# A change to a kernel

A Trainium2 kernel in raw Bass for eight cores. Each change is traced through the code before it is run; then its result is given, and at the end why.

## The inputs

From the reference program:

~~~python
D_MODEL = 1024
BATCH = 4
SEQ = 8192
DEPTH = 1
RET_HEADS = 4
RET_DK = 128
RET_DV = 256
RET_CHUNK = 128
SWA_HEADS = 8
SWA_KV_HEADS = 2
SWA_DH = 64
WINDOW = 128
D_FF = 4 * D_MODEL
EPS = 1e-6
RET_QK = RET_HEADS * RET_DK
RET_V = RET_HEADS * RET_DV
SWA_Q = SWA_HEADS * SWA_DH
SWA_KV = SWA_KV_HEADS * SWA_DH
IN_SPLITS = (RET_QK, RET_QK, RET_V, RET_V, SWA_Q, SWA_KV, SWA_KV, D_MODEL, D_MODEL)
D_IN = sum(IN_SPLITS)
SPLIT_IDX = tuple(int(i) for i in np.cumsum(IN_SPLITS)[:-1])
def setup_inputs(seed: int = 0) -> dict:
    key = jax.random.key(seed)
    ks = jax.random.split(key, 13)
    f32 = jnp.float32
    def dense(k, fan_in, fan_out):
        return jax.random.normal(k, (DEPTH, fan_in, fan_out), f32) * (fan_in ** -0.5)
    def gain(k):
        return 1.0 + 0.02 * jax.random.normal(k, (DEPTH, D_MODEL), f32)
    return {
        "x": jax.random.normal(ks[0], (BATCH, SEQ, D_MODEL), f32),
        "pre_mix_norm": gain(ks[1]),
        "w_in": dense(ks[2], D_MODEL, D_IN),
        "w_ret_out": dense(ks[3], RET_V, D_MODEL),
        "w_swa_out": dense(ks[4], SWA_Q, D_MODEL),
        "w_out": dense(ks[5], D_MODEL, D_MODEL),
        "sinks": 0.5 * jax.random.normal(ks[6], (DEPTH, SWA_HEADS), f32),
        "post_mix_norm": gain(ks[7]),
        "pre_mlp_norm": gain(ks[8]),
        "w_up": dense(ks[9], D_MODEL, D_FF),
        "w_down": dense(ks[10], D_FF, D_MODEL),
        "post_mlp_norm": gain(ks[11]),
    }
~~~

## The kernel

This version passes the check below. Parts that the changes do not touch are left out, as marked.

~~~python
import numpy as np
import ml_dtypes
import concourse.bass as bass
import concourse.mybir as mybir
from concourse.bass_utils import run_bass_kernel_spmd
F32 = mybir.dt.float32
BF16 = mybir.dt.bfloat16
ALU = mybir.AluOpType
AF = mybir.ActivationFunctionType
D = 1024
EPS = 1e-6
NT = 32
NP = 32
NI = NT + NP
NG = NT // 4
NGC = NT // 2
QR, KR, VR, GR, QS, KS, VS = 0, 512, 1024, 2048, 3072, 3584, 3712
def _consts(first_half):
    H = 4
    C = 128
    lg = np.log(1.0 - np.exp2(-5.0 - np.arange(H, dtype=np.float64)))
    i = np.arange(C, dtype=np.float64)
    dk = 128.0 ** -0.5
    diff = i[None, :] - i[:, None]
    DT = np.zeros((C, H, C))
    for h in range(H):
        DT[:, h, :] = np.where(diff >= 0, np.exp(lg[h] * np.where(diff >= 0, diff, 0.0)), 0.0) * dk
    GQ = np.zeros((C, H, C))
    for h in range(H):
        GQ[:, h, :] = np.exp(lg[h] * (i + 1.0))[None, :]
    KD = np.zeros((C, H, C))
    for h in range(H):
        KD[:, h, :] = (np.exp(lg[h] * (C - 1.0 - i)) * dk)[:, None]
    cd = [float(np.exp(lg[h] * C)) for h in range(H)]
    Hq = 8
    slopes = np.exp2(-8.0 / Hq * np.arange(1, Hq + 1, dtype=np.float64))
    E = np.zeros((2, 2, C, 4, C))
    for g in range(2):
        for r in range(4):
            sl = slopes[g * 4 + r]
            dist = i[None, :] - i[:, None]
            E[g, 1, :, r, :] = np.where(dist >= 0, np.exp(-sl * np.where(dist >= 0, dist, 0.0)), 0.0)
            dist = i[None, :] + 128.0 - i[:, None]
            E[g, 0, :, r, :] = np.where(dist < 128, np.exp(-sl * np.where(dist < 128, dist, 0.0)), 0.0)
    E0 = E[:, 0].copy()
    if first_half:
        E0[:] = 0.0
    ident = np.eye(128, dtype=np.float32).astype(ml_dtypes.bfloat16)
    return dict(
        c_dt=DT.reshape(C, 512).astype(np.float32),
        c_gq=GQ.reshape(C, 512).astype(np.float32),
        c_kd=KD.reshape(C, 512).astype(np.float32),
        c_e=np.ascontiguousarray(E.transpose(2, 0, 1, 3, 4)).reshape(C, 4 * 512).astype(np.float32),
        c_e0=np.ascontiguousarray(E0.transpose(1, 0, 2, 3)).reshape(C, 2 * 512).astype(np.float32),
        c_ident=ident,
    ), cd
class Sb:
    def __init__(self, nc):
        self.nc = nc
        self.off = 16384 + 256
        self.n = 0
    def __call__(self, shape, dtype, name):
        nb = 4 if dtype == F32 else 2
        for s in shape[1:]:
# ... lines 65 to 69 left out
        return t
    def ring(self, n, shape, dtype, name):
        return [self(shape, dtype, name) for _ in range(n)]
def build():
    nc = bass.Bass("TRN2", target_bir_lowering=False)
    _, cd = _consts(True)
    Tn = NT * 128
    def din(name, shape, dt=F32):
        return nc.dram_tensor(name, list(shape), dt, kind="ExternalInput").ap()
    x_d = din("x", [Tn, D])
    xp_d = din("xprev", [NP * 128, D])
    w_in_d = din("w_in", [D, 5888])
    w_ro_d = din("w_ret_out", [1024, D])
    w_so_d = din("w_swa_out", [512, D])
    w_o_d = din("w_out", [D, D])
    w_up_d = din("w_up", [D, 4096])
    w_dn_d = din("w_down", [4096, D])
# ... lines 87 to 90 left out
    sinks_d = din("sinks", [1, 8])
    c_dt_d = din("c_dt", [128, 512])
    c_gq_d = din("c_gq", [128, 512])
    c_kd_d = din("c_kd", [128, 512])
    c_e_d = din("c_e", [128, 2048])
    c_e0_d = din("c_e0", [128, 1024])
    c_id_d = din("c_ident", [128, 128], BF16)
    out_d = nc.dram_tensor("out", [Tn, D], F32, kind="ExternalOutput").ap()
    xT_d = nc.dram_tensor("xT_s", [NT, 128, 8 * 128], BF16, kind="Internal").ap()
    retT_d = nc.dram_tensor("retT_s", [NT, 128, 8 * 128], BF16, kind="Internal").ap()
    swaT_d = nc.dram_tensor("swaT_s", [NT, 128, 4 * 128], BF16, kind="Internal").ap()
    sem = nc.alloc_semaphore
    bank = [nc.alloc_psum_tensor("bank%d" % i, [128, 512], F32) for i in range(8)]
    bankh = [b[:].bitcast(BF16) for b in bank]
    sb = Sb(nc)
    ident = sb([128, 128], BF16, "ident")
    epst = sb([128, 1], F32, "eps")
    junk = sb([128, 1024], BF16, "junk")
    base = sb.off
    winA = sb([128, 8, 3840], BF16, "winA")
    gpre = sb([128, D], F32, "gpre")
    c_dt = sb([128, 512], F32, "c_dt")
    c_gq = sb([128, 512], F32, "c_gq")
    c_kd = sb([128, 512], F32, "c_kd")
    c_e = sb([128, 2048], F32, "c_e")
    c_e0 = sb([128, 1024], F32, "c_e0")
    ones64 = sb([128, 64], BF16, "ones64")
    sinkc = sb([128, 512], F32, "sinkc")
    sk8 = sb([128, 8], F32, "sk8")
    S = sb([128, 1024], F32, "S")
    Sbf = sb.ring(2, [128, 1024], BF16, "Sbf")
    xin = sb.ring(4, [128, D], F32, "xin")
    xs = sb.ring(2, [128, D], BF16, "xs")
    xT = sb.ring(3, [128, 8, 128], BF16, "xT")
    qrT = sb.ring(2, [128, 4, 128], BF16, "qrT")
    qdT = sb.ring(2, [128, 4, 128], BF16, "qdT")
    krT = sb.ring(2, [128, 4, 128], BF16, "krT")
    qsT = sb.ring(2, [128, 4, 128], BF16, "qsT")
    ksT = sb.ring(3, [128, 128], BF16, "ksT")
    vs = sb.ring(3, [128, 128], BF16, "vs")
    kdec = sb.ring(2, [128, 512], BF16, "kdec")
    v = sb.ring(2, [128, 1024], BF16, "v")
    sg = sb.ring(2, [128, 1024], F32, "sg")
    PT = sb.ring(2, [128, 4, 128], BF16, "PT")
    on = sb.ring(2, [128, 1024], F32, "on")
    ret = sb.ring(2, [128, 1024], BF16, "ret")
    retT = sb.ring(2, [128, 8, 128], BF16, "retT")
    es = sb.ring(2, [128, 512], F32, "es")
    pT = sb.ring(4, [128, 512], BF16, "pT")
    dn = sb.ring(2, [128, 512], F32, "dn")
    dn2 = sb.ring(2, [128, 512], F32, "dn2")
    swaT = sb.ring(2, [128, 512], BF16, "swaT")
    gst = sb.ring(2, [128, 4, 6], F32, "gnst")
    gmv = sb.ring(2, [128, 4, 2], F32, "gnmv")
    grs = sb.ring(2, [128, 4], F32, "gnrs")
    gnb = sb.ring(2, [128, 4], F32, "gnnb")
    fss = sb.ring(4, [128, 4], F32, "fss")
    frs = sb.ring(4, [128, 4], F32, "frs")
    sb.off = base
    wro = sb([128, 8, 1024], BF16, "wro")
    wso = sb([128, 4, 1024], BF16, "wso")
    wg = sb([128, 8, 2048], BF16, "wg")
    wo = sb([128, 8, 1024], BF16, "wo")
    gpm = sb([128, D], F32, "gpm")
    xTg = sb.ring(2, [128, 8, 512], BF16, "xTg")
# ... lines 156 to 166 left out
    sb.off = base
# ... lines 168 to 176 left out
    cxres = sb.ring(2, [128, D], F32, "cxres")
    cxo = sb.ring(2, [128, D], F32, "cxo")
    css = sb.ring(4, [128, 4], F32, "css")
    crs = sb.ring(4, [128, 4], F32, "crs")
    dss = sb.ring(4, [128, 4], F32, "dss")
    drs = sb.ring(4, [128, 4], F32, "drs")
    ld_const = sem("ld_const")
    ld_sk8 = sem("ld_sk8")
    ld_kr, ld_vr, ld_ksvs, ld_qr, ld_gr, ld_qs = [sem("ld_w_" + n) for n in ("kr", "vr", "ksvs", "qr", "gr", "qs")]
    ld_xin = [sem("ld_xin%d" % i) for i in range(4)]
    po_init = sem("po_init")
    ac_sk8 = sem("ac_sk8")
    ve_sink = sem("ve_sink")
# ... lines 190 to 193 left out
        sem(n) for n in ("ac_qr", "ve_qd", "ve_kr", "ac_qs", "ve_ks", "ve_vs", "ve_kd", "ac_v", "ve_v", "ac_g")]
    pe_rs, ve_pt, pe_ss, ac_es, po_p = sem("pe_rs"), sem("ve_pt"), sem("pe_ss"), sem("ac_es"), sem("po_p")
    pe_o, ve_bs, ve_ba, ac_gr, ve_g1, ve_g2, ac_on, ve_ret = [
        sem(n) for n in ("pe_o", "ve_bs", "ve_ba", "ac_gr", "ve_g1", "ve_g2", "ac_on", "ve_ret")]
    pe_kv, ve_S, ac_sb = sem("pe_kv"), sem("ve_S"), sem("ac_sb")
# ... lines 199 to 212 left out
        sem(n) for n in ("ac_bs", "ve_bsum", "ac_brs", "ve_brc", "ve_xo", "po_xo")]
# ... lines 214 to 220 left out
        sem(n) for n in ("ac_css", "ac_crs", "ve_crc", "ve_cxs", "pe_ctr", "ac_cxT")]
    pe_up, ac_rr, po_u, pe_dn = sem("pe_up"), sem("ac_rr"), sem("po_u"), sem("pe_dn")
    ac_ds, ve_dsum, ac_drs, ve_drc, ve_co, po_co = [
        sem(n) for n in ("ac_ds", "ve_dsum", "ac_drs", "ve_drc", "ve_co", "po_co")]
# ... lines 225 to 237 left out
        e.wait_ge(pe_z, 2 * NT)
        e.wait_ge(ac_brs, NT)
        e.wait_ge(ve_xo, 2 * NT)
        e.wait_ge(po_xo, NT)
        for i in range(2):
            e.wait_ge(st_x1[i], 16 * (NT // 2))
    def pe_first(pe):
        pe.wait_ge(ld_const, 16 * 7)
        pe.wait_ge(po_init, 4)
        def transposes(b, src, done):
            for k in range(8):
                ins = pe.transpose(out=bankh[b][:, k * 128:(k + 1) * 128], in_=src[:, k * 128:(k + 1) * 128],
                                   identity=ident[:])
            ins.then_inc(done, 1)
        def tr(i):
            pe.wait_ge(ve_xs, i + 1)
            if i >= 1:
                pe.wait_ge(ac_xT, i)
            if i - 1 >= NP:
                pe.wait_ge(ve_qd, i - NP)
            transposes(5, xs[i % 2], pe_tr)
        def tok(i, c0, n, b, off, done):
            for k in range(8):
                ins = pe.matmul(bank[b][:, off:off + n], lhsT=xT[i % 3][:, k, :], rhs=winA[:, k, c0:c0 + n],
                                start=(k == 0), stop=(k == 7))
            if done is not None:
                ins.then_inc(done, 1)
# ... lines 265 to 271 left out
        def proj(i):
            c = i - NP
            pe.wait_ge(ac_xT, i + 1)
            if c >= 0:
                pe.wait_ge(ld_qr, 16 * 8)
                if c >= 2:
                    pe.wait_ge(ve_dn, c - 1)
                feat(i, QR, 4, 5, pe_qr)
                if c >= 3:
                    pe.wait_ge(ve_rT, c - 2)
                elif c >= 1:
                    pe.wait_ge(ve_kr, c)
                feat(i, KR, 4, 6, pe_kr)
                pe.wait_ge(ld_qs, 16 * 32)
                pe.wait_ge(ve_vs, c + 1)
                feat(i, QS, 4, 7, pe_qs)
            if c >= -1:
                pe.wait_ge(ld_ksvs, 16 * 8)
                if c >= 0:
                    pe.wait_ge(ac_qs, c + 1)
                feat(i, KS, 1, 7, None)
                tok(i, VS, 128, 7, 128, pe_ksvs)
            pe.wait_ge(ld_kr, 16 * 8)
            if c >= 1:
                pe.wait_ge(ve_pt, c)
            elif i >= 1:
                pe.wait_ge(ve_kd, i)
            tok(i, KR, 512, 0, 0, pe_krt)
            pe.wait_ge(ld_vr, 16 * 8)
            if c >= 1:
                pe.wait_ge(ac_es, 4 * (c - 1) + 1)
            elif i >= 1:
                pe.wait_ge(ac_v, i)
            tok(i, VR, 512, 1, 0, pe_v)
            if c >= 1:
                pe.wait_ge(ac_es, 4 * (c - 1) + 2)
            elif i >= 2:
                pe.wait_ge(ve_S, 4 * (i - 2) + 2)
            elif i == 1:
                pe.wait_ge(ve_v, 1)
            tok(i, VR + 512, 512, 2, 0, pe_v)
            if c >= 0:
                pe.wait_ge(ld_gr, 16 * 8)
                if c >= 1:
                    pe.wait_ge(ac_es, 4 * (c - 1) + 3)
                else:
                    pe.wait_ge(ve_S, 4 * (i - 2) + 4)
                tok(i, GR, 512, 3, 0, pe_g)
                if c >= 1:
                    pe.wait_ge(ac_es, 4 * (c - 1) + 4)
                tok(i, GR + 512, 512, 4, 0, pe_g)
        def scores(c):
            pe.wait_ge(ve_kr, c + 1)
# ... lines 325 to 329 left out
            for h in range(4):
                ins = pe.matmul(bank[0][:, h * 128:(h + 1) * 128], lhsT=krT[c % 2][:, h, :], rhs=qrT[c % 2][:, h, :],
                                start=True, stop=True)
            ins.then_inc(pe_rs, 1)
            pe.wait_ge(ac_qs, c + 1)
            pe.wait_ge(ve_ks, c + 2)
# ... lines 336 to 375 left out
        def kv(i):
            pe.wait_ge(ve_kd, i + 1)
            pe.wait_ge(ac_v, i + 1)
            pe.wait_ge(ve_v, i + 1)
            for h in range(4):
                if h == 0:
                    if i + 1 < NI:
                        pe.wait_ge(ve_v, i + 2)
                    if i >= NP:
                        pe.wait_ge(ac_es, 4 * (i - NP) + 2)
                if h == 2:
                    if i + 1 >= NP and i + 1 < NI:
                        pe.wait_ge(ac_g, 2 * (i + 1 - NP) + 1)
                    if i >= NP:
                        pe.wait_ge(ac_es, 4 * (i - NP) + 3)
                    if i >= 1:
                        pe.wait_ge(ve_S, 4 * (i - 1) + 4)
                ins = pe.matmul(bank[2 + h // 2][:, (h % 2) * 256:(h % 2 + 1) * 256],
                                lhsT=kdec[i % 2][:, h * 128:(h + 1) * 128], rhs=v[i % 2][:, h * 256:(h + 1) * 256],
                                start=True, stop=True)
                if h % 2 == 1:
                    ins.then_inc(pe_kv, 1)
        def swaout(c):
# ... lines 399 to 408 left out
            for g in range(2):
# ... lines 410 to 412 left out
                for blk in range(2):
                    ins = pe.matmul(bank[5][g * 64:(g + 1) * 64, :], lhsT=ones64[:], rhs=pT[g * 2 + blk][:],
                                    start=(blk == 0), stop=(blk == 1))
            ins.then_inc(pe_sw, 1)
        def ret_tr(c):
            pe.wait_ge(ve_ret, c + 1)
            if c + 2 < NT:
                pe.wait_ge(ve_kr, c + 3)
            else:
                pe.wait_ge(ve_rT, c)
            transposes(6, ret[c % 2], pe_rt)
        tr(0)
        proj(0)
        tr(1)
        for i in range(NI):
            c = i - NP
            if c >= 0:
                scores(c)
            if i + 1 < NI:
# ... lines 432 to 438 left out
                if c >= 1:
                    ret_tr(c - 1)
            else:
                kv(i)
        ret_tr(NT - 1)
    def act_first(act):
        act.wait_ge(po_init, 4)
        act.wait_ge(ld_sk8, 16)
        act.activation(out=sk8[:], in_=sk8[:], func=AF.Exp).then_inc(ac_sk8, 1)
        def norm(i):
            act.wait_ge(ld_xin[i % 4], 16 * (i // 4 + 1))
            if i >= 2:
                act.wait_ge(pe_tr, i - 1)
            act.activation(out=xs[i % 2][:], in_=xin[i % 4][:], func=AF.Square,
                           accum_out=fss[i % 4][:, 0:1]).then_inc(ac_ss, 1)
            act.wait_ge(ac_ss, i + 1)
            act.activation(out=frs[i % 4][:, 0:1], in_=fss[i % 4][:, 0:1], func=AF.Sqrt, scale=1.0 / D,
                           bias=epst[:, 0:1]).then_inc(ac_rs, 1)
        def tr(i):
            act.wait_ge(pe_tr, i + 1)
            c = i - NP
            if c >= 3:
                act.wait_ge(pe_g, 2 * (c - 3) + 2)
            elif i >= 3:
                act.wait_ge(pe_v, 2 * (i - 3) + 2)
            if c >= 3:
                act.wait_ge(st_xT[c % 3], 16 * (c // 3))
            act.copy(out=xT[i % 3][:], in_=bankh[5][:, 0:1024].rearrange("p (k t) -> p k t", k=8)).then_inc(ac_xT, 1)
        def proj(i):
            c = i - NP
            if c >= 0:
                act.wait_ge(pe_qr, c + 1)
                if c >= 2:
                    act.wait_ge(pe_rs, c - 1)
                act.copy(out=qrT[c % 2][:].rearrange("p h t -> p (h t)"), in_=bank[5][:]).then_inc(ac_qr, 1)
                act.wait_ge(pe_qs, c + 1)
                if c >= 2:
                    act.wait_ge(pe_ss, 4 * (c - 1))
                act.copy(out=qsT[c % 2][:].rearrange("p h t -> p (h t)"), in_=bank[7][:]).then_inc(ac_qs, 1)
            act.wait_ge(pe_v, 2 * i + 1)
            if i >= 2:
                act.wait_ge(pe_kv, 2 * (i - 1))
            act.copy(out=v[i % 2][:, 0:512], in_=bank[1][:]).then_inc(ac_v, 1)
            if c >= 0:
                for hf in range(2):
                    act.wait_ge(pe_g, 2 * c + hf + 1)
                    if c >= 2:
                        act.wait_ge(ve_ret, c - 1)
                    act.activation(out=sg[c % 2][:, hf * 512:(hf + 1) * 512], in_=bank[3 + hf][:],
                                   func=AF.Silu).then_inc(ac_g, 1)
# ... lines 489 to 494 left out
        def o_gn(c):
# ... lines 496 to 501 left out
            for h in range(4):
                act.activation(out=on[c % 2][:, h * 256:(h + 1) * 256],
                               in_=bank[h // 2][:, (h % 2) * 256:(h % 2 + 1) * 256], func=AF.Identity,
                               bias=gnb[c % 2][:, h:h + 1], scale=grs[c % 2][:, h:h + 1]).then_inc(ac_on, 1)
        def state(i):
            c = i - NP
            act.wait_ge(ve_S, 4 * i + 4)
            if c >= 1:
                act.wait_ge(pe_o, 2 * c)
            act.copy(out=Sbf[(c + 1) % 2][:], in_=S[:]).then_inc(ac_sb, 1)
        norm(0)
        norm(1)
        tr(0)
        proj(0)
        tr(1)
        for i in range(NI):
            c = i - NP
            if i + 2 < NI:
                norm(i + 2)
            if c >= 0:
# ... lines 522 to 530 left out
    def dve_first(dve):
        dve.wait_ge(ac_sk8, 1)
        for g in range(2):
            for r in range(4):
                dve.tensor_copy(out=sinkc[g * 64:(g + 1) * 64, r * 128:(r + 1) * 128],
                                in_=sk8[g * 64:(g + 1) * 64, g * 4 + r:g * 4 + r + 1].to_broadcast([64, 128])
                                ).then_inc(ve_sink, 1)
        dve.wait_ge(ld_const, 16 * 7)
        dve.wait_ge(po_init, 4)
        def norm(i):
            dve.wait_ge(ac_rs, i + 1)
            dve.reciprocal(out=frs[i % 4][:, 1:2], in_=frs[i % 4][:, 0:1]).then_inc(ve_rc, 1)
            dve.wait_ge(ve_rc, i + 1)
            dve.scalar_tensor_tensor(out=xs[i % 2][:], in0=xin[i % 4][:], scalar=frs[i % 4][:, 1:2], in1=gpre[:],
                                     op0=ALU.mult, op1=ALU.mult).then_inc(ve_xs, 1)
        def proj(i):
            c = i - NP
            if c >= 0:
                dve.wait_ge(ac_qr, c + 1)
                if c >= 2:
                    dve.wait_ge(pe_o, 2 * (c - 1))
                dve.tensor_tensor(out=qdT[c % 2][:].rearrange("p h t -> p (h t)"), in0=bank[5][:], in1=c_gq[:],
                                  op=ALU.mult).then_inc(ve_qd, 1)
                dve.wait_ge(pe_kr, c + 1)
                if c >= 2:
                    dve.wait_ge(pe_rs, c - 1)
                dve.tensor_copy(out=krT[c % 2][:].rearrange("p h t -> p (h t)"), in_=bank[6][:]).then_inc(ve_kr, 1)
            if c >= -1:
                dve.wait_ge(pe_ksvs, c + 2)
                if c >= 2:
                    dve.wait_ge(pe_ss, 4 * (c - 1))
                    dve.wait_ge(pe_sw, c - 1)
                dve.tensor_copy(out=ksT[c % 3][:], in_=bank[7][:, 0:128]).then_inc(ve_ks, 1)
                dve.tensor_copy(out=vs[c % 3][:], in_=bank[7][:, 128:256]).then_inc(ve_vs, 1)
            dve.wait_ge(pe_krt, i + 1)
            if i >= 2:
                dve.wait_ge(pe_kv, 2 * (i - 1))
            dve.tensor_tensor(out=kdec[i % 2][:], in0=bank[0][:], in1=c_kd[:], op=ALU.mult).then_inc(ve_kd, 1)
            dve.wait_ge(pe_v, 2 * i + 2)
            dve.tensor_copy(out=v[i % 2][:, 512:1024], in_=bank[2][:]).then_inc(ve_v, 1)
# ... lines 571 to 576 left out
        def o_gn(c):
# ... lines 578 to 585 left out
            dve.wait_ge(ac_gr, c + 1)
            dve.reciprocal(out=rsd[:], in_=rsd[:]).then_inc(ve_g1, 1)
            dve.wait_ge(ve_g1, c + 1)
            dve.wait_ge(ve_ba, 4 * c + 4)
            dve.scalar_tensor_tensor(out=nb[:], in0=mv[:, :, 0], scalar=-1.0, in1=rsd[:], op0=ALU.mult,
                                     op1=ALU.mult).then_inc(ve_g2, 1)
            dve.wait_ge(ac_on, 4 * c + 4)
            dve.wait_ge(ac_g, 2 * c + 2)
            if c >= 2:
                dve.wait_ge(pe_rt, c - 1)
            dve.tensor_tensor(out=ret[c % 2][:], in0=on[c % 2][:], in1=sg[c % 2][:], op=ALU.mult).then_inc(ve_ret, 1)
        def state(i):
            c = i - NP
            for h in range(4):
                dve.wait_ge(pe_kv, 2 * i + h // 2 + 1)
                if i >= 1:
                    dve.wait_ge(ve_S, 4 * (i - 1) + h + 1)
                if c >= 0:
                    dve.wait_ge(ac_sb, c + 1)
                dve.scalar_tensor_tensor(out=S[:, h * 256:(h + 1) * 256], in0=S[:, h * 256:(h + 1) * 256], scalar=cd[h],
                                         in1=bank[2 + h // 2][:, (h % 2) * 256:(h % 2 + 1) * 256], op0=ALU.mult,
                                         op1=ALU.add).then_inc(ve_S, 1)
        def swaout(c):
            dve.wait_ge(pe_sw, c + 1)
            dve.wait_ge(ve_sink, 8)
            if c >= 2:
                dve.wait_ge(ve_sw, c - 1)
            dve.tensor_tensor(out=dn[c % 2][:], in0=bank[5][:], in1=sinkc[:], op=ALU.add).then_inc(ve_dn, 1)
            dve.wait_ge(ve_dn, c + 1)
            dve.reciprocal(out=dn2[c % 2][:], in_=dn[c % 2][:]).then_inc(ve_d2, 1)
            dve.wait_ge(ve_d2, c + 1)
            if c >= 2:
                dve.wait_ge(st_swaT[c % 2], 16 * (c // 2))
            dve.tensor_tensor(out=swaT[c % 2][:], in0=bank[4][:], in1=dn2[c % 2][:], op=ALU.mult).then_inc(ve_sw, 1)
        def ret_tr(c):
            dve.wait_ge(pe_rt, c + 1)
            if c >= 2:
                dve.wait_ge(st_retT[c % 2], 16 * (c // 2))
            dve.tensor_copy(out=retT[c % 2][:], in_=bankh[6][:, 0:1024].rearrange("p (k t) -> p k t", k=8)
                            ).then_inc(ve_rT, 1)
        norm(0)
        norm(1)
        proj(0)
        for i in range(NI):
            c = i - NP
            if i + 2 < NI:
                norm(i + 2)
            if c >= 0:
                scores(c)
# ... lines 635 to 639 left out
            if c >= 0:
                swaout(c)
                if c >= 1:
                    ret_tr(c - 1)
        ret_tr(NT - 1)
    def pool_first(pool):
        pool.memset(epst[:], EPS).then_inc(po_init, 1)
        for (s, c0, c1) in ((ld_kr, 512, 1024), (ld_vr, 1024, 2048), (ld_ksvs, 3584, 3840), (ld_qr, 0, 512),
                            (ld_gr, 2048, 3072)):
            for k in range(8):
                pool.dma_start(out=winA[:, k, c0:c1], in_=w_in_d[k * 128:(k + 1) * 128, c0:c1]).then_inc(s, 16)
        for k in range(8):
            for t4 in range(4):
                pool.dma_start(
                    out=winA[:, k, 3072 + t4 * 128:3072 + (t4 + 1) * 128].rearrange("p (g d) -> p g d", g=2, d=64),
                    in_=w_in_d[k * 128:(k + 1) * 128, 3072:3584].rearrange("p (g t d) -> p t g d", g=2, t=4, d=64)[:, t4]
                ).then_inc(ld_qs, 16)
        pool.memset(ones64[:], 1.0).then_inc(po_init, 1)
        pool.memset(S[:], 0.0).then_inc(po_init, 1)
        pool.memset(Sbf[0][:], 0.0).then_inc(po_init, 1)
        pool.wait_ge(ld_const, 16 * 7)
        for c in range(NT):
            for j in range(4):
                g, blk = divmod(j, 2)
                pool.wait_ge(ac_es, 4 * c + j + 1)
                if c >= 1:
                    pool.wait_ge(pe_sw, c)
                if blk == 0 and c == 0:
                    ec = c_e0[:, g * 512:(g + 1) * 512]
                else:
                    ec = c_e[:, j * 512:(j + 1) * 512]
                pool.tensor_tensor(out=pT[j][:], in0=es[j % 2][:], in1=ec, op=ALU.mult).then_inc(po_p, 1)
    def sp_first(sp):
        for t_, d_ in ((c_dt, c_dt_d), (c_gq, c_gq_d), (c_kd, c_kd_d), (c_e, c_e_d), (c_e0, c_e0_d), (ident, c_id_d)):
            sp.dma_start(out=t_[:], in_=d_[:, :]).then_inc(ld_const, 16)
        sp.dma_start(out=gpre[:], in_=g_pre_d[0:1, :].partition_broadcast(128)).then_inc(ld_const, 16)
        sp.dma_start(out=sk8[:], in_=sinks_d[0:1, :].partition_broadcast(128)).then_inc(ld_sk8, 16)
        def load(i):
            src = xp_d[i * 128:(i + 1) * 128, :] if i < NP else x_d[(i - NP) * 128:(i - NP + 1) * 128, :]
            if i >= 4:
                sp.wait_ge(ve_xs, i - 3)
            sp.dma_start(out=xin[i % 4][:], in_=src).then_inc(ld_xin[i % 4], 16)
        def stores(i):
            c = i - NP
            if c >= 0:
                sp.wait_ge(ve_sw, c + 1)
                sp.dma_start(out=swaT_d[c], in_=swaT[c % 2][:]).then_inc(st_swaT[c % 2], 16)
                sp.wait_ge(ac_xT, i + 1)
                sp.dma_start(out=xT_d[c], in_=xT[i % 3][:].rearrange("p k t -> p (k t)")).then_inc(st_xT[c % 3], 16)
                if c >= 1:
                    sp.wait_ge(ve_rT, c)
                    sp.dma_start(out=retT_d[c - 1], in_=retT[(c - 1) % 2][:].rearrange("p k t -> p (k t)")
                                 ).then_inc(st_retT[(c - 1) % 2], 16)
        for i in range(3):
            load(i)
        for i in range(NI):
            if i >= 1:
                stores(i - 1)
            if i + 3 < NI:
                load(i + 3)
        stores(NI - 1)
        sp.wait_ge(ve_rT, NT)
        c = NT - 1
        sp.dma_start(out=retT_d[c], in_=retT[c % 2][:].rearrange("p k t -> p (k t)")).then_inc(st_retT[c % 2], 16)
# ... lines 704 to 764 left out
        ss, rs = ssr[c % 4], rsr[c % 4]
# ... lines 766 to 772 left out
        ss, rs = ssr[c % 4], rsr[c % 4]
# ... lines 774 to 776 left out
        dve.reciprocal(out=rs[:, 1:2], in_=rs[:, 0:1]).then_inc(rcd, 1)
# ... lines 778 to 781 left out
    def act_second(act):
        after_first(act)
        def merge(g, dt):
            n = 8 * g + dt
            b = 4 * (dt % 2)
            act.wait_ge(pe_gr, n + 1)
            if n >= 2:
                act.wait_ge(ve_t1, n - 1)
            act.activation(out=sgr[dt % 2][:], in_=bank[b + 2][:], func=AF.Sigmoid).then_inc(ac_sgr, 1)
            act.wait_ge(pe_gs, n + 1)
            if n >= 2:
                act.wait_ge(ve_t2, n - 1)
            act.activation(out=sgs[dt % 2][:], in_=bank[b + 3][:], func=AF.Sigmoid).then_inc(ac_sgs, 1)
        def out(g):
            for cc in range(4):
                post_act(act, 4 * g + cc, 2 * cc, 2 * cc + 1, bss, brs, pe_z, ac_bs, ve_bsum, ac_brs)
        for g in range(NG):
            merge(g, 0)
            merge(g, 1)
            if g >= 1:
                out(g - 1)
            for dt in range(2, 8):
                merge(g, dt)
        out(NG - 1)
    def dve_second(dve):
        after_first(dve)
        dve.wait_ge(ld_gpm, 16)
        def merge(g, dt):
            n = 8 * g + dt
            b = 4 * (dt % 2)
            if n >= 2:
                dve.wait_ge(po_m, n - 1)
            dve.wait_ge(pe_yr, n + 1)
            dve.wait_ge(ac_sgr, n + 1)
            dve.tensor_tensor(out=t1[dt % 2][:], in0=bank[b][:], in1=sgr[dt % 2][:], op=ALU.mult).then_inc(ve_t1, 1)
            dve.wait_ge(pe_ys, n + 1)
            dve.wait_ge(ac_sgs, n + 1)
            dve.tensor_tensor(out=t2[dt % 2][:], in0=bank[b + 1][:], in1=sgs[dt % 2][:], op=ALU.mult).then_inc(ve_t2, 1)
        def out(g):
            for cc in range(4):
                c = 4 * g + cc
                if c >= 2:
                    dve.wait_ge(st_x1[c % 2], 16 * (c // 2))
                post_dve(dve, c, 2 * cc, 2 * cc + 1, bss, brs, gpm, xo[c % 2], ac_bs, ve_bsum, ac_brs, ve_brc, ve_xo)
        for g in range(NG):
            merge(g, 0)
            merge(g, 1)
            if g >= 1:
                out(g - 1)
            for dt in range(2, 8):
                merge(g, dt)
        out(NG - 1)
# ... lines 834 to 872 left out
        sp.dma_start(out=gpm[:], in_=g_pm_d[0:1, :].partition_broadcast(128)).then_inc(ld_gpm, 16)
# ... lines 874 to 978 left out
    def dve_third(dve):
        after_second(dve)
        dve.wait_ge(ld_gc, 32)
        def prep(g):
            for cc in range(2):
                c = 2 * g + cc
                dve.wait_ge(ac_crs, c + 1)
                dve.reciprocal(out=crs[c % 4][:, 1:2], in_=crs[c % 4][:, 0:1]).then_inc(ve_crc, 1)
                dve.wait_ge(ve_crc, c + 1)
                dve.scalar_tensor_tensor(out=cxs[c % 2][:], in0=cxin[c % 2][:], scalar=crs[c % 4][:, 1:2], in1=gpl[:],
                                         op0=ALU.mult, op1=ALU.mult).then_inc(ve_cxs, 1)
        prep(0)
        for g in range(NGC):
            if g + 1 < NGC:
                prep(g + 1)
            for cc in range(2):
                c = 2 * g + cc
                if c >= 2:
                    dve.wait_ge(st_out[c % 2], 16 * (c // 2))
                post_dve(dve, c, 4 + 2 * cc, 5 + 2 * cc, dss, drs, gpml, cxo[c % 2], ac_ds, ve_dsum, ac_drs, ve_drc, ve_co)
    def pool_third(pool):
        after_second(pool)
        for q in range(4):
            for k in range(8):
                pool.dma_start(out=wup[:, k, q * 1024:(q + 1) * 1024],
                               in_=w_up_d[k * 128:(k + 1) * 128, q * 1024:(q + 1) * 1024]).then_inc(ld_wup[q], 16)
        for j in range(8):
            pool.dma_start(out=wdn[:, j * 4:(j + 1) * 4, :],
                           in_=w_dn_d[j * 512:(j + 1) * 512, :].rearrange("(j p) c -> p j c", p=128)
                           ).then_inc(ld_wdn[j // 2], 16)
        for g in range(NGC):
            for ft in range(32):
                n = 32 * g + ft
                pool.wait_ge(ac_rr, n + 1)
                if g >= 1 and ft == 0:
                    pool.wait_ge(pe_dn, 4 * g)
                pool.tensor_tensor(out=uT[:, ft, :], in0=rr[n % 2][:], in1=rr[n % 2][:], op=ALU.mult).then_inc(po_u, 1)
            for cc in range(2):
                c = 2 * g + cc
                pool.wait_ge(ve_co, 2 * c + 2)
                pool.wait_ge(ld_cr[c % 2], 16 * (c // 2 + 1))
                pool.tensor_tensor(out=cxo[c % 2][:], in0=cxo[c % 2][:], in1=cxres[c % 2][:],
                                   op=ALU.add).then_inc(po_co, 1)
    def sp_third(sp):
        after_second(sp)
        sp.dma_start(out=gpl[:], in_=g_pl_d[0:1, :].partition_broadcast(128)).then_inc(ld_gc, 16)
        sp.dma_start(out=gpml[:], in_=g_pml_d[0:1, :].partition_broadcast(128)).then_inc(ld_gc, 16)
        def cx_load(c):
            if c >= 2:
                sp.wait_ge(ve_cxs, c - 1)
            sp.dma_start(out=cxin[c % 2][:], in_=out_d[c * 128:(c + 1) * 128, :]).then_inc(ld_cx[c % 2], 16)
        def cr_load(c):
            if c >= 2:
                sp.wait_ge(po_co, c - 1)
            sp.dma_start(out=cxres[c % 2][:], in_=out_d[c * 128:(c + 1) * 128, :]).then_inc(ld_cr[c % 2], 16)
        cx_load(0)
        cx_load(1)
        for g in range(NGC):
            if g + 1 < NGC:
                cx_load(2 * g + 2)
                cx_load(2 * g + 3)
            cr_load(2 * g)
            cr_load(2 * g + 1)
            for cc in range(2):
                c = 2 * g + cc
                sp.wait_ge(po_co, c + 1)
                sp.wait_ge(ld_cx[c % 2], 16 * (c // 2 + 1))
                sp.dma_start(out=out_d[c * 128:(c + 1) * 128, :], in_=cxo[c % 2][:]).then_inc(st_out[c % 2], 16)
        for i in range(2):
            sp.wait_ge(st_out[i], 16 * (NT // 2))
    with nc.Block() as block:
        @block.tensor
        def _(pe):
            pe_first(pe)
            pe_second(pe)
            pe_third(pe)
        @block.scalar
        def _(act):
            act_first(act)
            act_second(act)
            act_third(act)
        @block.vector
        def _(dve):
            dve_first(dve)
            dve_second(dve)
            dve_third(dve)
        @block.gpsimd
        def _(pool):
            pool_first(pool)
            pool_second(pool)
            pool_third(pool)
        @block.sync
        def _(sp):
            sp_first(sp)
            sp_second(sp)
            sp_third(sp)
    return nc
_W_KEYS = ("w_in", "w_ret_out", "w_swa_out", "w_out", "w_up", "w_down", "pre_mix_norm", "post_mix_norm",
           "pre_mlp_norm", "post_mlp_norm", "sinks")
def make_in_maps(inputs, ncores):
    x = np.asarray(inputs["x"], dtype=np.float32)
    B, Tseq, _ = x.shape
    per_seq = Tseq // (NT * 128)
    assert B * per_seq == ncores
    w = {}
    for k in _W_KEYS:
        a = np.asarray(inputs[k], dtype=np.float32)
        w[k] = np.ascontiguousarray(a[0] if a.ndim == 3 else a.reshape(1, -1))
    cfirst, _ = _consts(True)
    cother, _ = _consts(False)
    maps = []
    for c in range(ncores):
        b, h = divmod(c, per_seq)
        t0 = h * NT * 128
        m = dict(w)
        m["x"] = np.ascontiguousarray(x[b, t0:t0 + NT * 128])
        if h == 0:
            m["xprev"] = np.zeros((NP * 128, D), np.float32)
        else:
            m["xprev"] = np.ascontiguousarray(x[b, t0 - NP * 128:t0])
        m.update(cfirst if h == 0 else cother)
        maps.append(m)
    return maps
def kernel(x, pre_mix_norm, w_in, w_ret_out, w_swa_out, w_out, sinks, post_mix_norm, pre_mlp_norm, w_up, w_down,
           post_mlp_norm):
    inputs = dict(x=x, pre_mix_norm=pre_mix_norm, w_in=w_in, w_ret_out=w_ret_out, w_swa_out=w_swa_out, w_out=w_out,
# ... lines 1105 to 1118 left out
~~~

## The check

Each version is built for the chip and then run in the instruction-level simulator with its race detector on. The run must end, and the outputs must be finite and agree with the reference within bounds. A version can fail by a data race, a semaphore race, a deadlock, NaN or inf, wrong values, a read of memory that it has not written, or a refusal by the build. The simulator fills memory that was never written with NaN and refuses most reads of bytes that still belong to an earlier tile.

## Change 1, to the kernel above

~~~diff
--- before.py
+++ after.py
@@ -10,7 +10,9 @@
 D = 1024
 EPS = 1e-6
 NT = 32
-NP = 32
+NP = 1
+NX = 31
+NGX = (NX + 3) // 4
 NI = NT + NP
 NG = NT // 4
 NGC = NT // 2
@@ -45,6 +47,8 @@
     E0 = E[:, 0].copy()
     if first_half:
         E0[:] = 0.0
+    j = np.arange(NX * C, dtype=np.float64)
+    PD = np.exp(lg[None, :] * (NX * C - 1.0 - j)[:, None]) * dk
     ident = np.eye(128, dtype=np.float32).astype(ml_dtypes.bfloat16)
     return dict(
         c_dt=DT.reshape(C, 512).astype(np.float32),
@@ -53,6 +57,7 @@
         c_e=np.ascontiguousarray(E.transpose(2, 0, 1, 3, 4)).reshape(C, 4 * 512).astype(np.float32),
         c_e0=np.ascontiguousarray(E0.transpose(1, 0, 2, 3)).reshape(C, 2 * 512).astype(np.float32),
         c_ident=ident,
+        c_pd=np.ascontiguousarray(PD.reshape(NX, C, H).transpose(1, 0, 2)).reshape(C, NX * H).astype(np.float32),
     ), cd
 class Sb:
     def __init__(self, nc):
@@ -77,7 +82,7 @@
     def din(name, shape, dt=F32):
         return nc.dram_tensor(name, list(shape), dt, kind="ExternalInput").ap()
     x_d = din("x", [Tn, D])
-    xp_d = din("xprev", [NP * 128, D])
+    xp_d = din("xprev", [(NX + NP) * 128, D])
     w_in_d = din("w_in", [D, 5888])
     w_ro_d = din("w_ret_out", [1024, D])
     w_so_d = din("w_swa_out", [512, D])
@@ -94,6 +99,8 @@
     c_kd_d = din("c_kd", [128, 512])
     c_e_d = din("c_e", [128, 2048])
     c_e0_d = din("c_e0", [128, 1024])
+    gT_d = din("pre_mix_norm_T", [128, 8])
+    c_pd_d = din("c_pd", [128, NX * 4])
     c_id_d = din("c_ident", [128, 128], BF16)
     out_d = nc.dram_tensor("out", [Tn, D], F32, kind="ExternalOutput").ap()
     xT_d = nc.dram_tensor("xT_s", [NT, 128, 8 * 128], BF16, kind="Internal").ap()
@@ -117,11 +124,17 @@
     ones64 = sb([128, 64], BF16, "ones64")
     sinkc = sb([128, 512], F32, "sinkc")
     sk8 = sb([128, 8], F32, "sk8")
-    S = sb([128, 1024], F32, "S")
-    Sbf = sb.ring(2, [128, 1024], BF16, "Sbf")
     xin = sb.ring(4, [128, D], F32, "xin")
     xs = sb.ring(2, [128, D], BF16, "xs")
     xT = sb.ring(3, [128, 8, 128], BF16, "xT")
+    S = sb([128, 1024], F32, "S")
+    gst = sb.ring(2, [128, 4, 6], F32, "gnst")
+    gmv = sb.ring(2, [128, 4, 2], F32, "gnmv")
+    grs = sb.ring(2, [128, 4], F32, "gnrs")
+    gnb = sb.ring(2, [128, 4], F32, "gnnb")
+    fss = sb.ring(4, [128, 4], F32, "fss")
+    frs = sb.ring(4, [128, 4], F32, "frs")
+    shared = sb.off
     qrT = sb.ring(2, [128, 4, 128], BF16, "qrT")
     qdT = sb.ring(2, [128, 4, 128], BF16, "qdT")
     krT = sb.ring(2, [128, 4, 128], BF16, "krT")
@@ -140,12 +153,20 @@
     dn = sb.ring(2, [128, 512], F32, "dn")
     dn2 = sb.ring(2, [128, 512], F32, "dn2")
     swaT = sb.ring(2, [128, 512], BF16, "swaT")
-    gst = sb.ring(2, [128, 4, 6], F32, "gnst")
-    gmv = sb.ring(2, [128, 4, 2], F32, "gnmv")
-    grs = sb.ring(2, [128, 4], F32, "gnrs")
-    gnb = sb.ring(2, [128, 4], F32, "gnnb")
-    fss = sb.ring(4, [128, 4], F32, "fss")
-    frs = sb.ring(4, [128, 4], F32, "frs")
+    Sbf = sb.ring(2, [128, 1024], BF16, "Sbf")
+    sb.off = shared
+    nt = sb([128, 8, 512], F32, "nt")
+    xb = sb.ring(6, [128, 2, D], BF16, "xb")
+    wk = sb([128, 8, 512], BF16, "wk")
+    pxT = sb.ring(2, [128, 8, 128], BF16, "pxT")
+    pkd = sb.ring(8, [128, 512], BF16, "pkd")
+    wkf = sb([128, 8, 512], F32, "wkf")
+    sb.off -= 16384
+    ntb = sb([128, 8, 512], BF16, "ntb")
+    sb.off += 8192
+    gT = sb([128, 8], F32, "gT")
+    c_pd = sb([128, NX * 4], F32, "c_pd")
+    pss = sb.ring(4, [128, 8], F32, "pss")
     sb.off = base
     wro = sb([128, 8, 1024], BF16, "wro")
     wso = sb([128, 4, 1024], BF16, "wso")
@@ -180,6 +201,12 @@
     crs = sb.ring(4, [128, 4], F32, "crs")
     dss = sb.ring(4, [128, 4], F32, "dss")
     drs = sb.ring(4, [128, 4], F32, "drs")
+    ld_ident, ld_gT, ld_wkf = sem("ld_ident"), sem("ld_gT"), sem("ld_wkf")
+    ld_xp = [sem("ld_xp%d" % i) for i in range(6)]
+    ve_wk, pe_ptr, ac_pxT, ac_pss, ve_pms, ve_pr2, ve_prd = [
+        sem(n) for n in ("ve_wk", "pe_ptr", "ac_pxT", "ac_pss", "ve_pms", "ve_pr2", "ve_prd")]
+    pe_pk, ve_pkd, pe_pn, ve_pn, ac_nb, pe_pS, ve_S0 = [
+        sem(n) for n in ("pe_pk", "ve_pkd", "pe_pn", "ve_pn", "ac_nb", "pe_pS", "ve_S0")]
     ld_const = sem("ld_const")
     ld_sk8 = sem("ld_sk8")
     ld_kr, ld_vr, ld_ksvs, ld_qr, ld_gr, ld_qs = [sem("ld_w_" + n) for n in ("kr", "vr", "ksvs", "qr", "gr", "qs")]
@@ -241,9 +268,162 @@
         e.wait_ge(po_xo, NT)
         for i in range(2):
             e.wait_ge(st_x1[i], 16 * (NT // 2))
+    def pe_prefix(pe):
+        pe.wait_ge(ld_ident, 16)
+        def tr(i):
+            pe.wait_ge(ld_xp[i // 2 % 6], 16 * (i // 12 + 1))
+            if i >= 2:
+                pe.wait_ge(ac_pxT, i - 1)
+            for k in range(8):
+                ins = pe.transpose(out=bankh[i % 2][:, k * 128:(k + 1) * 128],
+                                   in_=xb[i // 2 % 6][:, i % 2, k * 128:(k + 1) * 128], identity=ident[:])
+            ins.then_inc(pe_ptr, 1)
+        def keys(i):
+            pe.wait_ge(ac_pxT, i + 1)
+            if i == 0:
+                pe.wait_ge(ve_wk, 8)
+            if i >= 2:
+                pe.wait_ge(ve_pkd, i - 1)
+            for k in range(8):
+                ins = pe.matmul(bank[2 + i % 2][:], lhsT=pxT[i % 2][:, k, :], rhs=wk[:, k, :],
+                                start=(k == 0), stop=(k == 7))
+            ins.then_inc(pe_pk, 1)
+        def outer(gi, ft):
+            n = 8 * gi + ft
+            pe.wait_ge(ve_pkd, min(4 * gi + 4, NX))
+            if n >= 4:
+                pe.wait_ge(ve_pn, n - 3)
+            for i in range(4 * gi, min(4 * gi + 4, NX)):
+                ins = pe.matmul(bank[4 + n % 4][:], lhsT=xb[i // 2 % 6][:, i % 2, ft * 128:(ft + 1) * 128],
+                                rhs=pkd[i % 8][:], start=(i == 4 * gi), stop=(i == min(4 * gi + 3, NX - 1)))
+            ins.then_inc(pe_pn, 1)
+        tr(0)
+        tr(1)
+        for i in range(NX):
+            keys(i)
+            if i + 2 < NX:
+                tr(i + 2)
+            if i >= 4:
+                outer(i // 4 - 1, 2 * (i % 4))
+                outer(i // 4 - 1, 2 * (i % 4) + 1)
+        done = 8 * (NX // 4 - 1) + 2 * (NX % 4)
+        for n in range(done, 8 * NGX):
+            outer(n // 8, n % 8)
+        pe.wait_ge(ld_vr, 16 * 8)
+        pe.wait_ge(ve_pkd, NX)
+        for ft in range(8):
+            pe.wait_ge(ac_nb, ft + 1)
+            for h in range(4):
+                ins = pe.matmul(bank[h][:, 0:256], lhsT=ntb[:, ft, h * 128:(h + 1) * 128],
+                                rhs=winA[:, ft, VR + h * 256:VR + (h + 1) * 256], start=(ft == 0), stop=(ft == 7))
+        ins.then_inc(pe_pS, 1)
+    def act_prefix(act):
+        for i in range(NX):
+            act.wait_ge(ld_xp[i // 2 % 6], 16 * (i // 12 + 1))
+            if i >= 1:
+                act.wait_ge(ac_pss, i)
+            if i >= 4:
+                act.wait_ge(ve_prd, i - 3)
+            act.activation(out=junk[:], in_=xb[i // 2 % 6][:, i % 2, :], func=AF.Square,
+                           accum_out=pss[i % 4][:, 0:1]).then_inc(ac_pss, 1)
+            act.wait_ge(pe_ptr, i + 1)
+            if i >= 2:
+                act.wait_ge(pe_pk, i - 1)
+            act.copy(out=pxT[i % 2][:], in_=bankh[i % 2][:, 0:1024].rearrange("p (k t) -> p k t", k=8)
+                     ).then_inc(ac_pxT, 1)
+        for ft in range(8):
+            act.wait_ge(ve_pn, 8 * (NGX - 1) + ft + 1)
+            act.activation(out=ntb[:, ft, :], in_=nt[:, ft, :], func=AF.Copy, scale=gT[:, ft:ft + 1]).then_inc(ac_nb, 1)
+    def dve_prefix(dve):
+        dve.wait_ge(ld_wkf, 16 * 8)
+        dve.wait_ge(ld_gT, 32)
+        for k in range(8):
+            dve.tensor_scalar(out=wk[:, k, :], in0=wkf[:, k, :], scalar1=gT[:, k:k + 1], scalar2=None,
+                              op0=ALU.mult).then_inc(ve_wk, 1)
+        def keys(i):
+            ss = pss[i % 4]
+            dve.wait_ge(ac_pss, i + 1)
+            if i >= 4:
+                dve.wait_ge(ve_pkd, i - 3)
+            dve.tensor_scalar(out=ss[:, 1:2], in0=ss[:, 0:1], scalar1=1.0 / D, scalar2=EPS, op0=ALU.mult,
+                              op1=ALU.add).then_inc(ve_pms, 1)
+            dve.wait_ge(ve_pms, i + 1)
+            dve.reciprocal(out=ss[:, 2:3], in_=ss[:, 1:2]).then_inc(ve_pr2, 1)
+            dve.wait_ge(ve_pr2, i + 1)
+            dve.tensor_scalar(out=ss[:, 4:8], in0=c_pd[:, 4 * i:4 * i + 4], scalar1=ss[:, 2:3], scalar2=None,
+                              op0=ALU.mult).then_inc(ve_prd, 1)
+            dve.wait_ge(ve_prd, i + 1)
+            dve.wait_ge(pe_pk, i + 1)
+            if i >= 8:
+                dve.wait_ge(pe_pn, 8 * (i // 4 - 1))
+            dve.tensor_tensor(out=pkd[i % 8][:].rearrange("p (h d) -> p h d", h=4),
+                              in0=bank[2 + i % 2][:].rearrange("p (h d) -> p h d", h=4),
+                              in1=ss[:, 4:8].unsqueeze(2).to_broadcast([128, 4, 128]), op=ALU.mult).then_inc(ve_pkd, 1)
+        def outer(gi, ft):
+            n = 8 * gi + ft
+            dve.wait_ge(pe_pn, n + 1)
+            if gi == 0:
+                dve.tensor_copy(out=nt[:, ft, :], in_=bank[4 + n % 4][:]).then_inc(ve_pn, 1)
+            else:
+                dve.wait_ge(ve_pn, n - 7)
+                dve.tensor_tensor(out=nt[:, ft, :], in0=bank[4 + n % 4][:], in1=nt[:, ft, :], op=ALU.add
+                                  ).then_inc(ve_pn, 1)
+        for i in range(NX):
+            keys(i)
+            if i >= 4:
+                outer(i // 4 - 1, 2 * (i % 4))
+                outer(i // 4 - 1, 2 * (i % 4) + 1)
+        done = 8 * (NX // 4 - 1) + 2 * (NX % 4)
+        for n in range(done, 8 * NGX):
+            outer(n // 8, n % 8)
+        dve.wait_ge(pe_pS, 1)
+        for h in range(4):
+            dve.tensor_copy(out=S[:, h * 256:(h + 1) * 256], in_=bank[h][:, 0:256]).then_inc(ve_S0, 1)
+    def pool_prefix(pool):
+        pool.memset(epst[:], EPS).then_inc(po_init, 1)
+        def load(p):
+            if p >= 6:
+                pool.wait_ge(pe_pn, 8 * ((p - 6) // 2 + 1))
+                pool.wait_ge(pe_ptr, min(2 * (p - 6) + 2, NX))
+                pool.wait_ge(ac_pss, min(2 * (p - 6) + 2, NX))
+            n = min(2, NX - 2 * p)
+            pool.dma_start(out=xb[p % 6][:, 0:n, :],
+                           in_=xp_d[p * 256:p * 256 + n * 128, :].rearrange("(c p) d -> p c d", p=128)
+                           ).then_inc(ld_xp[p % 6], 16)
+        def weights(w, c0, c1):
+            for k in range(8):
+                pool.dma_start(out=winA[:, k, c0:c1], in_=w_in_d[k * 128:(k + 1) * 128, c0:c1]).then_inc(w, 16)
+        for p in range(6):
+            load(p)
+        weights(ld_vr, 1024, 2048)
+        load(6)
+        weights(ld_kr, 512, 1024)
+        load(7)
+        weights(ld_ksvs, 3584, 3840)
+        load(8)
+        weights(ld_qr, 0, 512)
+        load(9)
+        for k in range(8):
+            for t4 in range(4):
+                pool.dma_start(
+                    out=winA[:, k, 3072 + t4 * 128:3072 + (t4 + 1) * 128].rearrange("p (g d) -> p g d", g=2, d=64),
+                    in_=w_in_d[k * 128:(k + 1) * 128, 3072:3584].rearrange("p (g t d) -> p t g d", g=2, t=4, d=64)[:, t4]
+                ).then_inc(ld_qs, 16)
+            if k == 3:
+                load(10)
+        load(11)
+        weights(ld_gr, 2048, 3072)
+        for p in range(12, (NX + 1) // 2):
+            load(p)
+    def sp_prefix(sp):
+        sp.dma_start(out=ident[:], in_=c_id_d[:, :]).then_inc(ld_ident, 16)
+        sp.dma_start(out=gT[:], in_=gT_d[:, :]).then_inc(ld_gT, 16)
+        sp.dma_start(out=c_pd[:], in_=c_pd_d[:, :]).then_inc(ld_gT, 16)
+        for k in range(8):
+            sp.dma_start(out=wkf[:, k, :], in_=w_in_d[k * 128:(k + 1) * 128, KR:KR + 512]).then_inc(ld_wkf, 16)
     def pe_first(pe):
-        pe.wait_ge(ld_const, 16 * 7)
-        pe.wait_ge(po_init, 4)
+        pe.wait_ge(ld_const, 16 * 6)
+        pe.wait_ge(po_init, 2)
         def transposes(b, src, done):
             for k in range(8):
                 ins = pe.transpose(out=bankh[b][:, k * 128:(k + 1) * 128], in_=src[:, k * 128:(k + 1) * 128],
@@ -314,8 +494,6 @@
                 pe.wait_ge(ld_gr, 16 * 8)
                 if c >= 1:
                     pe.wait_ge(ac_es, 4 * (c - 1) + 3)
-                else:
-                    pe.wait_ge(ve_S, 4 * (i - 2) + 4)
                 tok(i, GR, 512, 3, 0, pe_g)
                 if c >= 1:
                     pe.wait_ge(ac_es, 4 * (c - 1) + 4)
@@ -421,7 +599,9 @@
             else:
                 pe.wait_ge(ve_rT, c)
             transposes(6, ret[c % 2], pe_rt)
+        pe.wait_ge(ve_pn, 8 * NGX)
         tr(0)
+        pe.wait_ge(ve_S0, 4)
         proj(0)
         tr(1)
         for i in range(NI):
@@ -442,7 +622,7 @@
                 kv(i)
         ret_tr(NT - 1)
     def act_first(act):
-        act.wait_ge(po_init, 4)
+        act.wait_ge(po_init, 2)
         act.wait_ge(ld_sk8, 16)
         act.activation(out=sk8[:], in_=sk8[:], func=AF.Exp).then_inc(ac_sk8, 1)
         def norm(i):
@@ -512,6 +692,7 @@
         norm(0)
         norm(1)
         tr(0)
+        act.wait_ge(pe_pS, 1)
         proj(0)
         tr(1)
         for i in range(NI):
@@ -535,8 +716,8 @@
                 dve.tensor_copy(out=sinkc[g * 64:(g + 1) * 64, r * 128:(r + 1) * 128],
                                 in_=sk8[g * 64:(g + 1) * 64, g * 4 + r:g * 4 + r + 1].to_broadcast([64, 128])
                                 ).then_inc(ve_sink, 1)
-        dve.wait_ge(ld_const, 16 * 7)
-        dve.wait_ge(po_init, 4)
+        dve.wait_ge(ld_const, 16 * 6)
+        dve.wait_ge(po_init, 2)
         def norm(i):
             dve.wait_ge(ac_rs, i + 1)
             dve.reciprocal(out=frs[i % 4][:, 1:2], in_=frs[i % 4][:, 0:1]).then_inc(ve_rc, 1)
@@ -600,6 +781,8 @@
                 dve.wait_ge(pe_kv, 2 * i + h // 2 + 1)
                 if i >= 1:
                     dve.wait_ge(ve_S, 4 * (i - 1) + h + 1)
+                else:
+                    dve.wait_ge(ve_S0, h + 1)
                 if c >= 0:
                     dve.wait_ge(ac_sb, c + 1)
                 dve.scalar_tensor_tensor(out=S[:, h * 256:(h + 1) * 256], in0=S[:, h * 256:(h + 1) * 256], scalar=cd[h],
@@ -625,6 +808,7 @@
                             ).then_inc(ve_rT, 1)
         norm(0)
         norm(1)
+        dve.wait_ge(ac_nb, 8)
         proj(0)
         for i in range(NI):
             c = i - NP
@@ -643,21 +827,10 @@
                     ret_tr(c - 1)
         ret_tr(NT - 1)
     def pool_first(pool):
-        pool.memset(epst[:], EPS).then_inc(po_init, 1)
-        for (s, c0, c1) in ((ld_kr, 512, 1024), (ld_vr, 1024, 2048), (ld_ksvs, 3584, 3840), (ld_qr, 0, 512),
-                            (ld_gr, 2048, 3072)):
-            for k in range(8):
-                pool.dma_start(out=winA[:, k, c0:c1], in_=w_in_d[k * 128:(k + 1) * 128, c0:c1]).then_inc(s, 16)
-        for k in range(8):
-            for t4 in range(4):
-                pool.dma_start(
-                    out=winA[:, k, 3072 + t4 * 128:3072 + (t4 + 1) * 128].rearrange("p (g d) -> p g d", g=2, d=64),
-                    in_=w_in_d[k * 128:(k + 1) * 128, 3072:3584].rearrange("p (g t d) -> p t g d", g=2, t=4, d=64)[:, t4]
-                ).then_inc(ld_qs, 16)
         pool.memset(ones64[:], 1.0).then_inc(po_init, 1)
-        pool.memset(S[:], 0.0).then_inc(po_init, 1)
-        pool.memset(Sbf[0][:], 0.0).then_inc(po_init, 1)
-        pool.wait_ge(ld_const, 16 * 7)
+        pool.wait_ge(ld_const, 16 * 6)
+        pool.wait_ge(pe_pS, 1)
+        pool.wait_ge(ac_nb, 8)
         for c in range(NT):
             for j in range(4):
                 g, blk = divmod(j, 2)
@@ -670,12 +843,12 @@
                     ec = c_e[:, j * 512:(j + 1) * 512]
                 pool.tensor_tensor(out=pT[j][:], in0=es[j % 2][:], in1=ec, op=ALU.mult).then_inc(po_p, 1)
     def sp_first(sp):
-        for t_, d_ in ((c_dt, c_dt_d), (c_gq, c_gq_d), (c_kd, c_kd_d), (c_e, c_e_d), (c_e0, c_e0_d), (ident, c_id_d)):
+        for t_, d_ in ((c_dt, c_dt_d), (c_gq, c_gq_d), (c_kd, c_kd_d), (c_e, c_e_d), (c_e0, c_e0_d)):
             sp.dma_start(out=t_[:], in_=d_[:, :]).then_inc(ld_const, 16)
         sp.dma_start(out=gpre[:], in_=g_pre_d[0:1, :].partition_broadcast(128)).then_inc(ld_const, 16)
         sp.dma_start(out=sk8[:], in_=sinks_d[0:1, :].partition_broadcast(128)).then_inc(ld_sk8, 16)
         def load(i):
-            src = xp_d[i * 128:(i + 1) * 128, :] if i < NP else x_d[(i - NP) * 128:(i - NP + 1) * 128, :]
+            src = xp_d[(NX + i) * 128:(NX + i + 1) * 128, :] if i < NP else x_d[(i - NP) * 128:(i - NP + 1) * 128, :]
             if i >= 4:
                 sp.wait_ge(ve_xs, i - 3)
             sp.dma_start(out=xin[i % 4][:], in_=src).then_inc(ld_xin[i % 4], 16)
@@ -1049,26 +1222,31 @@
     with nc.Block() as block:
         @block.tensor
         def _(pe):
+            pe_prefix(pe)
             pe_first(pe)
             pe_second(pe)
             pe_third(pe)
         @block.scalar
         def _(act):
+            act_prefix(act)
             act_first(act)
             act_second(act)
             act_third(act)
         @block.vector
         def _(dve):
+            dve_prefix(dve)
             dve_first(dve)
             dve_second(dve)
             dve_third(dve)
         @block.gpsimd
         def _(pool):
+            pool_prefix(pool)
             pool_first(pool)
             pool_second(pool)
             pool_third(pool)
         @block.sync
         def _(sp):
+            sp_prefix(sp)
             sp_first(sp)
             sp_second(sp)
             sp_third(sp)
@@ -1084,6 +1262,7 @@
     for k in _W_KEYS:
         a = np.asarray(inputs[k], dtype=np.float32)
         w[k] = np.ascontiguousarray(a[0] if a.ndim == 3 else a.reshape(1, -1))
+    w["pre_mix_norm_T"] = np.ascontiguousarray(w["pre_mix_norm"].reshape(8, 128).T)
     cfirst, _ = _consts(True)
     cother, _ = _consts(False)
     maps = []
@@ -1093,9 +1272,9 @@
         m = dict(w)
         m["x"] = np.ascontiguousarray(x[b, t0:t0 + NT * 128])
         if h == 0:
-            m["xprev"] = np.zeros((NP * 128, D), np.float32)
+            m["xprev"] = np.zeros(((NX + NP) * 128, D), np.float32)
         else:
-            m["xprev"] = np.ascontiguousarray(x[b, t0 - NP * 128:t0])
+            m["xprev"] = np.ascontiguousarray(x[b, t0 - (NX + NP) * 128:t0])
         m.update(cfirst if h == 0 else cother)
         maps.append(m)
     return maps
~~~

### Trace

1. Hunks in order.
 - Constants: `NP = 1`, `NX = 31`, `NGX = 8`; new table `c_pd` [128,124]; `xprev` stays 32 tiles.
 - DRAM inputs: `pre_mix_norm_T` and `c_pd`.
 - SBUF: `gst` to `frs` move up, `S` moves behind `xT`, `Sbf` moves last; a prefix overlay starts at `shared` (`nt`, `xb`, `wk`, `pxT`, `pkd`, `wkf`/`ntb`, `gT`, `c_pd`, `pss`).
 - New semaphores and five prefix functions, using banks 0-1 (transposes), 2-3 (keys), 4-7 (outer products), then 0-3 (state).
 - `ld_const` waits go 7 to 6, `po_init` 4 to 2; memsets of `S` and `Sbf[0]` are removed.
 - One `ve_S` wait before `GR` is removed; `ve_pn`, `ve_S0`, `pe_pS`, `ac_nb` waits are added at the joins.
 - The host adds `pre_mix_norm_T`, and `load` reads rows from `NX + i`.

2. Arithmetic of the new scheme. The old prefix sums decay·k·v, with both k and v carrying the factor rsqrt(ms). Here `pkd` is raw k times `c_pd` times `ss[:, 2:3]`, the reciprocal of ms+EPS, so both factors are taken at once. `outer` gives [feature, 512] = x.T @ pkd; the last matmul contracts features of `ntb` with `winA[:, ft, VR...]`, giving [dk, 256] per head. The gain enters k through `wk` and v through `ntb`; `reshape(8, 128).T` puts g[k*128+p] at [p,k]. The exponent `NX * C - 1 - j` leaves S as it stands after tile 30, and the remaining tile uses `cd` and `c_kd` as before. For h = 0, far tokens underflow to 0, harmlessly. For the first half x is 0, ms is EPS, the reciprocal is 1e6, and 0·1e6 is 0, so no NaN arises.

3. Space. From `shared`, the prefix takes 16384+24576+8192+4096+8192+16384 = 77824, plus about 656. `sb.off -= 16384`, an 8192-byte `ntb`, then `+= 8192` restores the offset. `shared` is near 136300, so the end is near 214800, below the 229376 bytes that the Trainium skill's SBUF page gives as active per partition. The margin exceeds 5 KiB. The refusal test in `__call__` is left out.

4. Pool loads against slot reuse. Pair p uses `xb[p % 6]`, wait value 16*(i//12+1). Pair 15: n = min(2, 31-30) = 1, slot 3, third load, and tile 30 waits 16*3. Does load 6 wait on something that itself needs load 6? It wants `pe_pn` 8, the end of group 0 at PE step i=7, where `tr` has reached tile 9, pair 4: already loaded. Load 8 wants 16, step 11, tile 13, pair 6. Load 14 wants 40, step 23, tile 25, pair 12. Every needed pair precedes in the queue. Transposes, outer products and ACT squares of the old slot are all in the load's waits. The fp32-to-bf16 cast is issued from GpSimd, as the skill's DMA page requires.

5. PE, ACT, DVE steady loop.
 - `tr(i)` overwrites bank i%2 after `ac_pxT` i-1, so tile i-2 is copied out. ACT refills `pxT[i % 2]` after `pe_pk` i-1, tile i-2 consumed.
 - `keys(i)` reuses bank 2+i%2 after `ve_pkd` i-1.
 - DVE refills `pkd[i % 8]`: i=8 waits `pe_pn` 8, i=12 waits 16; i=30 waits 48, group 5, which covers tile 22. The slot's old reader is finished in each case.
 - `outer` n=4 waits `ve_pn` 1, freeing bank 4; DVE adds `nt[:, ft]` after `ve_pn` n-7, the count after operation n-8.
 - First trip: PE step 4 waits `ve_pkd` 4, which DVE `keys(3)` supplies with `pe_pk` 4. Neither engine waits on a later step.
 - `pss`: ACT at i waits `ve_prd` i-3, and DVE rewrites columns 4:8 after `ve_pkd` i-3.

6. Tail. `done` = 8*6 + 2*3 = 54; the loop's last step, i=30, issues n=52 and 53. So 54..63 follow on both engines. Group 7 takes tiles 28-30, waits min(32,31) = 31, and stops at i = 30. Total `pe_pn` = `ve_pn` = 64 = 8*NGX.

7. First use of each small operand. ACT reads `gT` with no `ld_gT` wait: is it ordered? It waits `ve_pn` 57 or more, and DVE passed `ld_gT` 32 before that. `ntb` overlays `wkf`: DVE's reads of `wkf` raise `ve_wk` to 8, PE `keys(0)` waits for that, and `ve_pn` follows from it. `winA` V columns are read after `ld_vr` 128. Banks 0-3 are taken for the state after `ac_nb`, behind all ACT copies in ACT's strict FIFO, and after `ve_pkd` 31. ScalarE Copy with a [128,1] scale is within the pointer operands the skill names; the builder's own handling is not printed.

8. Handover of the overlay. The old buffers `qrT` through `vs`, `kdec` and `v` lie over `nt`; `sg` starts inside `nt` and runs into `xb`; `pT` lies over `wk` and `pxT`; `Sbf` over `pkd` and `ntb`.
 - ACT's first writes there (`v` in `proj(0)`) follow `act.wait_ge(pe_pS, 1)`, and PE reached that through `ac_nb` 8.
 - DVE's first writes, `ksT[-1 % 3 = 2]`, `vs[2]`, `kdec[0]`, follow `dve.wait_ge(ac_nb, 8)` and its own `pe_pS` wait.
 - Pool's `pT` follows both waits.
 - SP writes only `xin`, `gpre`, the constants and `sk8`, all outside the overlay.

9. Joins on PSUM. `tr(0)` into bank 5 follows `ve_pn` 64. `proj(0)` writes banks 7, 0, 1, 2 after `ve_S0` 4, so DVE has read banks 0-3. The removed wait is the suspect: at i=1, c=0 it would be `ve_S` 4*(-1)+4 = 0, already empty. Bank 3's previous user is the state matmul, closed by `ve_S0`. `kv(0)` reaches bank 3 only after `ac_g` 1, and bank 2 after `ve_v` 2, both from `proj(1)`.

10. The small NP elsewhere. `proj(1)` waits `ve_vs` 1, raised by c = -1. `VR + 512` takes the `i == 1` arm, `ve_v` 1. `tr(2)` waits `ve_qd` 1. ACT `tr(3)`, c=2, waits `pe_v` 2, the end of tile 0's last use of `xT[0]`. `tr(4)`, c=3, waits `pe_g` 2 and `st_xT[0]` 16, tile c=0. `kv(1)` waits `ve_S` 4. The rest of `scores`, `o_gn` and the loop body of `act_first` are partly left out, so their formulas at i=1 cannot be checked.

11. Removed blocks. S is now filled by four copies; `state(0)` waits `ve_S0` h+1. `Sbf[0]` loses its memset: ACT `state(0)`, c=-1, writes `Sbf[0]`, and DVE's `ac_sb` 1 at c=0 shows one such write was already expected. Its call line is left out. `po_init` now has two increments (`epst`, `ones64`) and every printed wait is 2. `ld_const` has five plus `gpre` = 6. `ident` is covered by `ld_ident`. Every new multi-DMA semaphore is waited at its full total, or has one load in flight.

12. Weighing. No printed line leads to a fault. The riskiest new access is DVE's and ACT's writing of `kdec`, `ksT` and `v` over `nt`, closed by `dve.wait_ge(ac_nb, 8)` and `act.wait_ge(pe_pS, 1)`. Remaining risk sits in left-out waits evaluated with NP = 1 and in builder acceptance of the new operands. The forecast is that the version passes.

Verdict before the run: it passes the check (chance of passing: 84 in 100).

### Result

The version passed the check. It also gave the right result on a Trainium2 chip.

## Why change 1 passed

A near version failed with a data race:

~~~text
RaceCondition: Single-core race (core 0)
WRITE(wkf_99_142) without proper synchronization with prior op WRITE(gT_101_144) that updates ld_gT to 16, but this WRITE only waited on ld_gT >= 0. Both are SDMA packets (numbered per (queue, engine) ring, over the whole run, in the order their producers registered them): prior is packets on HWDGE queue of SP (qSPDynamicHW) engines 0,1,2,3,4,5,6,7,8,9,10,11,12,13,14,15 (#1 on engine 0); current is packets on HWDGE queue of SP (qSPDynamicHW) engines 0,1,2,3,4,5,6,7,8,9,10,11,12,13,14,15 (#7 on engine 0): same ring (engine 0), but no packet from #1 up to (not including) #7 carries DMB or WB, an [cut]
[cut]
~~~

From that version to this one (the hunks that bear on the fault; 6 others are left out):

~~~diff
--- before.py
+++ after.py
@@ -164,4 +164,5 @@
     sb.off -= 16384
     ntb = sb([128, 8, 512], BF16, "ntb")
+    sb.off += 8192
     gT = sb([128, 8], F32, "gT")
     c_pd = sb([128, NX * 4], F32, "c_pd")
~~~

The near version broke in the layout of the prefix overlay. `wkf` is [128, 8, 512] in F32, 16384 bytes per partition, and `sb.off -= 16384` steps back over all of it so that `ntb`, only 8192 bytes, can reuse its start. `sb.off += 8192` then skips the other half, so `gT`, `c_pd` and `pss` begin where `wkf` ends.

The near version lacks that line. There `gT` starts 8192 bytes into `wkf`, exactly at the slice `wkf[:, 4, :]`, since one slice is 2048 bytes. `c_pd` and `pss` fall in the same slice.

The message fits. In `sp_prefix` the queue order is `ident` (0), `gT` (1), `c_pd` (2), then `wkf` slices 0 to 7 as 3 to 10. Packet #7 is slice 4, and prior #1 is `gT`. The message names both buffers; no wait lies between the two DMAs. The Trainium skill's DMA page states the deciding rule: two DMAs through the same engine are not ordered, and only a wait on the completion semaphore orders them. Had they landed in issue order, the weights would have covered the gains before `dve_prefix` read them; that outcome was not run.

With disjoint bytes the issue order of these loads stops mattering, and DVE's waits on `ld_wkf` 128 and `ld_gT` 32 cover the reads.

The trace in hindsight. The forecast was right. Step 3 decided the layout: its sum of 77824 plus 656 recounts, and it says that `+= 8192` "restores the offset". It took the line as part of a space sum, though, and did not ask whether `gT`, `c_pd` or `pss` would otherwise share bytes with a load of `wkf`. Step 7 asked about `gT` only for ordering before its reads. Step 12 ranked a different access as riskiest. Steps 10 and 11 left parts of `scores`, `o_gn` and the `act_first` loop body open. The pass settles those for the simulator, and the stated chip result shows that the builder accepts the new operands and the device gives right values.

To carry over. When an allocator offset is moved back to overlay a smaller buffer on a larger one, work out the byte at which every later buffer starts, and check that it lies at or beyond the larger buffer's end, or that waits order the accesses to the bytes they share. DMAs into shared bytes are not ordered by being on one queue.
